# A change to a kernel

A Trainium2 kernel in raw Bass. Each change is traced through the code before it is run; then its result is given, and at the end why.

## The inputs

From the reference program:

~~~python
D_MODEL = 1024
BATCH = 1
SEQ = 256
DEPTH = 2
MEM_LEN = 256
EPS = 1e-6
MIX_WIDTH = D_MODEL
GROUP_WIDTH = MIX_WIDTH // 4
GLA_HEADS = 4
GLA_DV = GROUP_WIDTH // GLA_HEADS
GLA_DK = GLA_DV // 2
GLA_RANK = 16
GLA_TAU = 16.0
GLA_CHUNK = 64
POOL_WINDOWS = (2, 4, 8, 16)
POOL_GROUPS = len(POOL_WINDOWS)
POOL_CG = GROUP_WIDTH // POOL_GROUPS
DSA_HEADS = 4
DSA_DH = GROUP_WIDTH // DSA_HEADS
IDX_HEADS = 8
IDX_DIM = 32
DSA_TOPK_MAX = 256
DSA_QBLOCK = 128
SGU_GROUPS = 4
SGU_CHUNK = 128
SGU_CG = GROUP_WIDTH // SGU_GROUPS
REL_BUCKETS = 32
REL_MAX_DIST = 128
XA_HEADS = 4
XA_DH = 64
D_FF = 2816
N_EXPERTS = 8
TOP_K = 2
D_FF_EXPERT = 3584
IN_SPLITS = (
    GLA_HEADS * GLA_DK, GLA_HEADS * GLA_DK, GROUP_WIDTH, GROUP_WIDTH, GLA_RANK,
    GROUP_WIDTH,
    GROUP_WIDTH, GROUP_WIDTH, GROUP_WIDTH, IDX_HEADS * IDX_DIM, IDX_DIM, IDX_HEADS,
    2 * GROUP_WIDTH,
)
IN_WIDTH = sum(IN_SPLITS)
kernel_name = 'hybrid_parallel_group_block'
F32 = jnp.float32
~~~

The reference program's inputs, by name, type and shape:

~~~text
x: float32 [1, 256, 1024]
mem: float32 [1, 256, 1024]
rel_bias: float32 [32, 4]
final_norm: float32 [1024]
norm_mix: float32 [2, 1024]
w_in: float32 [2, 1024, 2616]
gla_wa2: float32 [2, 16, 128]
gla_ba: float32 [2, 128]
gla_norm: float32 [2, 256]
pool_w: float32 [2, 4, 64, 64]
pool_b: float32 [2, 4, 64]
pool_scale: float32 [2, 256]
sgu_ln_g: float32 [2, 256]
sgu_ln_b: float32 [2, 256]
sgu_w: float32 [2, 4, 128, 128]
sgu_b: float32 [2, 4, 128]
w_out: float32 [2, 1024, 1024]
norm_xa: float32 [2, 1024]
norm_mem: float32 [2, 1024]
xa_wq: float32 [2, 1024, 256]
xa_wkv: float32 [2, 1024, 512]
xa_wo: float32 [2, 256, 1024]
norm_ffn: float32 [2, 1024]
ffn_w1: float32 [1, 1024, 2816]
ffn_w3: float32 [1, 1024, 2816]
ffn_w2: float32 [1, 2816, 1024]
router: float32 [1, 1024, 8]
moe_w1: float32 [1, 8, 1024, 3584]
moe_w3: float32 [1, 8, 1024, 3584]
moe_w2: float32 [1, 8, 3584, 1024]
~~~

## The kernel

This version passes the check below. Parts that the changes do not touch are left out, as marked.

~~~python
import math
from contextlib import ExitStack
import numpy as np
import concourse.bass as bass
from concourse import mybir
P = 128
F32 = mybir.dt.float32
F32R = mybir.dt.float32r
I32 = mybir.dt.int32
U8 = mybir.dt.uint8
ALU = mybir.AluOpType
ACT = mybir.ActivationFunctionType
AX = mybir.AxisListType.X
SEQ, D, DEPTH, MEM = 256, 1024, 2, 256
TT = SEQ // P
KT = D // P
GW = 256
EPS = 1e-6
HEADS = 4
GLA_DK, GLA_DV, GLA_RANK, CHUNK = 32, 64, 16, 64
IDX_HEADS, IDX_DIM, TOPK = 8, 32, 64
DH = 64
WINDOWS = (2, 4, 8, 16)
PAD = 16
N_EXP, FE, FF = 8, 3584, 2816
BUCKETS, MAX_DIST = 32, 128
IN_W = 2616
RING = 7
LAYER_TURNS = 5
JOB_TURNS = 3
FC = 512
NCH = FE // FC
MAX_JOBS = N_EXP + 3
PIECE, NB = 1024, 4
QP = 4096 // PIECE
JOB_UNITS = [(1, 0), (3, 0)] + [x for c in range(1, NCH) for x in ((1, c), (3, c), (2, c - 1))] + [(2, NCH - 1)]
UNIT_OF = {x: u for u, x in enumerate(JOB_UNITS)}
JOB_PIECES = QP * len(JOB_UNITS)
def after(unit):
    return QP * UNIT_OF[unit] + QP - 1 + NB
FFN_TILES = (4, 3, 3, 3, 3, 3, 3)
NEG, MARK, HALF = -3.0e38, -3.4e38, -3.2e38
C_AQ, C_AV, C_AG, C_LR, C_BU = 0, 256, 512, 768, 784
C_CQ, C_CK, C_CV, C_QI, C_KI, C_WI, C_UV = 1040, 1296, 1552, 1808, 2064, 2096, 2104
IN_UNITS = ((C_QI, C_UV), (0, 512), (C_AG, C_BU), (C_CQ, C_CV), (C_CV, C_QI), (C_BU, C_CQ), (C_UV, IN_W))
U_QI, U_A, U_AG, U_CQ, U_CV, U_BU, U_UV = range(7)
U_WKV, U_WOUT, U_WQ, U_WO = 0, 1, 5, 6
WOUT_ORDER = (1, 0, 3, 2)
R_MIX, R_XA, R_MEM, R_FFN, R_BA, R_PB, R_PS, R_SB, N_ROWS = 0, 8, 16, 24, 32, 33, 35, 37, 41
CONST = {}
# ... lines 51 to 55 left out
CONST_W = _at
def shape_constants():
# ... lines 58 to 60 left out
    def put(name, v):
        c[:, CONST[name][0]:CONST[name][1]] = v
# ... lines 63 to 77 left out
    gla = np.ascontiguousarray(np.tile(gla[:, None, :], (1, HEADS, 1)).reshape(P, HEADS * P)).astype(np.float32)
# ... lines 79 to 87 left out
def build(nc, A, out):
    ctx = ExitStack()
    with ctx:
        def sb(name, shape, dt=F32):
            return ctx.enter_context(nc.sbuf_tensor(name, shape, dt))
        def sem(name):
            return ctx.enter_context(nc.semaphore(name))
        ring = sb("ring", [P, RING, 4096])
# ... lines 96 to 98 left out
        base = nc.sbuf_base
        xnT = sb("xnT", [P, KT, SEQ])
        mixT = xnT
        memT = sb("memT", [P, KT, MEM])
        qidx = sb("qidx", [P, 1024])
        qT = sb("qT", [P, 2, SEQ])
        kT = sb("kT", [P, 2, SEQ])
# ... lines 106 to 109 left out
        glab = sb("glab", [P, 512])
        kdec = sb("kdec", [P, 512])
        Sst = sb("Sst", [P, 3, GW])
        bu = sb("bu", [P, 2, PAD + SEQ])
        pw1 = sb("pw1", [P, 2, PAD + SEQ])
        stretch = nc.sbuf_base - base
        def over(name, shape):
            n = 4 * int(np.prod(shape[1:]))
            assert over.at + n <= stretch
            t = nc.alloc_sbuf_tensor_at(name, shape, F32R, offset=base + over.at, align_bytes=32)
            over.at += n
            return t
        over.at = 0
        w_hi, w_lo = over("w_hi", [P, NB, PIECE]), over("w_lo", [P, NB, PIECE])
        xg_hi, xg_lo = over("xg_hi", [P, KT, P]), over("xg_lo", [P, KT, P])
        at_hi, at_lo = over("at_hi", [P, 4, P]), over("at_lo", [P, 4, P])
        pw2 = sb("pw2", [P, 2, PAD + SEQ])
        uvg = sb("uvg", [P, TT, 512])
        bias = sb("bias", [P, HEADS, 256])
        r2 = sb("r2", [P, 2048])
        bc = sb("bc", [P, 3, GW])
        wsT = sb("wsT", [P, 4, P])
        pwbd = sb("pwbd", [P, 2, P])
        wa2 = sb("wa2", [GLA_RANK, P])
        prow = sb("prow", [N_ROWS, P])
        pcol = sb("pcol", [P, N_ROWS])
        routw = sb("routw", [P, KT, N_EXP])
        wis = sb("wis", [P, TT, IDX_HEADS])
        score = sb("score", [P, 2, 256])
        m8 = sb("m8", [P, 8])
        tick = sb("tick", [P, 2])
        zeros = sb("zeros", [P, GW])
        kxT = sb("kxT", [P, 2, MEM])
        vx = sb("vx", [P, 2, GW])
        st = sb("st", [P, 96])
        tabi = sb("tabi", [1, 16], I32)
        jobt = sb("jobt", [P, TT, 2, MAX_JOBS + 1])
        def cc(name, a=0, b=None):
            lo, hi = CONST[name]
            return cst[:, lo + a:hi if b is None else lo + b]
        ident = cc("ident")
        ps = [ctx.enter_context(nc.psum_tensor(f"bank{i}", [P, 512], F32)) for i in range(8)]
        def v3(t, a, b, x):
            return t[:, a:b].rearrange("p (x y) -> p x y", x=x)
        def xT(kt):
            return ps[kt // 2][:, 256 * (kt % 2):256 * (kt % 2) + 256]
# ... lines 156 to 172 left out
        osq = v3(kdec, 0, 512, 2)
        vn = uvg[:, :, 256:512]
        oxT = kT
        f_sil, f_act = v3(glab, 0, 512, 2), v3(kdec, 0, 512, 2)
        xnf = xnT[:, :, :].rearrange("p k m -> p (k m)")
        j_sil = [t[:, :, :].rearrange("p a b -> p (a b)") for t in (kxT, vx)]
        j_act = pw2[:, :, :].rearrange("p a b -> p (a b)")[:, 0:FC]
        yrow = uvg[:, :, :].rearrange("p a b -> p (a b)")
        hot, hotg, hotgT = (bc[:, i, :].rearrange("p (t s) -> p t s", t=2) for i in range(3))
        fnorm = bias[:, :, :].rearrange("p h x -> p (h x)")
# ... lines 183 to 188 left out
        names = """loaded_h loaded_mem loaded_const loaded_par loaded_fnorm bias_rows bias_hank stored v_chain a_chain
            g_chain bias_ps hank_ps bias_done h_upd ss_ready ms_ready rstd_ready xr_ready xT_ps xT_v xT_a
            par_free zeroed wkv_scaled pcol_ps pcol_done wsm_done ws_ps ws_done la_ready ls_ready b_ready
            eb_ready qe_ready r2_zero qbd_done kd_ready att_ps att_done kd_ps kdr_done kv_ps s_ready o_ps osq
            ms_gla r_gla og_done pool_out vms vr vn_done sg_ps od_done pt1_ps pt0_ps pt1_v pt1_a pt0_v pv_ps
            oc_done mt_ps mt_v mt_a xpv_ps ox_done xo_ps xo_done f_h f_s f_a  rlog_ps top_diff top_exp
            sel_ready rank_ps jobs_ready j_h1 j_h3 j_s j_a j_tps j_th j_t j_yps j_yv j_ya j_g j_gps j_gtps j_gh j_gl
            j_gt j_c1 j_cv loaded_nffn hi_ready lo_ready piece_free fin_ms fin_r fin scored dots_ps rel lg p xmx xp xpt_ps xpt_a lg_ps xlg_ps xpt_v""".split()
        S = {n: sem(n) for n in names}
        arrived = [sem(f"arrived{i}") for i in range(RING)]
        slot_free = [sem(f"slot_free{i}") for i in range(RING)]
        GROUPS = ("qi", "ki", "a", "av", "lr", "ag", "logit", "q", "k", "cv", "bu", "uv0", "uv1", "kx", "vx", "y", "xq", "wout", "xout")
        ENDS = {"ki": (U_QI, 0), "av": (U_A, 0), "ag": (U_AG, 0), "k": (U_CQ, 0), "cv": (U_CV, 0), "bu": (U_BU, 0),
# ... lines 202 to 205 left out
        rev = nc.dram_tensor("bias_scratch", (HEADS, 384), F32, kind="Internal")
        block = ctx.enter_context(nc.Block())
        def chain(eng, s):
            n = [0]
            def link(ins):
                n[0] += 1
                ins.then_inc(s, 1)
                eng.wait_ge(s, n[0])
            def restart():
                n[0] = 0
                eng.sem_clear(s)
            return link, restart
        def rows(ap, n):
            return ap.rearrange("(r c) -> r c", c=P)
        @block.sync
        def _(sp):
            sp.dma_start(xr, A["mem"][0].rearrange("(t p) d -> p t d", p=P)).then_inc(S["loaded_mem"], 16)
            sp.dma_start(h[:, :, :], A["x"][0].rearrange("(t p) d -> p t d", p=P)).then_inc(S["loaded_h"], 16)
            sp.dma_start(cst[:, :], consts).then_inc(S["loaded_const"], 16)
            sp.dma_start(uvg[:, 1, :], glam).then_inc(S["loaded_const"], 16)
            sp.dma_start(routw[:, :, :], A["router"][0].rearrange("(k p) e -> p k e", p=P)).then_inc(S["loaded_const"], 16)
            sp.dma_start(gla[0:BUCKETS, 0:384], onehot).then_inc(S["loaded_const"], 16)
            sp.dma_start(kdec[0:BUCKETS, 0:HEADS], A["rel_bias"]).then_inc(S["loaded_const"], 16)
            sp.dma_start(glab[:, 0:P], flip).then_inc(S["loaded_const"], 16)
            with sp.Fori(0, DEPTH) as layer:
                lay = bass.ds(layer, 1)
# ... lines 232 to 251 left out
                def unit(t, s, dst, src):
                    sp.wait_ge(slot_free[s], 1)
                    sp.wait_ge(slot_free[s], turn[t])
                    sp.dma_start(dst, src).then_inc(arrived[s], 16)
# ... lines 256 to 278 left out
            def job_loads(j, e):
                turns = [sp.snap(j * JOB_TURNS + (2 * LAYER_TURNS - 3 + t + 1)) for t in range(JOB_TURNS)]
                ex = bass.ds(e, 1)
                for u, (w, c) in enumerate(JOB_UNITS):
                    slot = ring[:, u % RING, :]
                    sp.wait_ge(slot_free[u % RING], 1)
                    sp.wait_ge(slot_free[u % RING], turns[u // RING])
                    if w == 2:
                        dst, src = v3(slot, 0, 4096, 4), A["moe_w2"][0, ex, FC * c:FC * c + FC, :]
                    else:
                        dst, src = v3(slot, 0, 4096, KT), A[f"moe_w{w}"][0, ex, :, FC * c:FC * c + FC]
                    sp.dma_start(dst, src.rearrange("e (k p) c -> p (e k) c", p=P)).then_inc(arrived[u % RING], 16)
# ... lines 291 to 306 left out
        def _(gp):
            link, restart = chain(gp, S["g_chain"])
            def take_wait():
                link(gp.tensor_tensor(tick[:, 0:1], tick[:, 1:2], tick[:, 1:2], ALU.add))
            link(gp.memset(tick[:, :], 0.0))
            gp.memset(zeros[:, :], 0.0).then_inc(S["zeroed"], 1)
            link(gp.memset(bu[:, :, 0:PAD], 0.0))
            link(gp.memset(pw1[:, :, 0:PAD], 0.0))
            link(gp.memset(pw2[:, :, 0:PAD], 0.0))
            gp.memset(pwbd[:, :, :], 0.0).then_inc(S["par_free"], 1)
            gp.wait_ge(S["zeroed"], 1)
            gp.wait_ge(S["loaded_const"], 96)
            link(gp.tensor_copy(gmask[:, :], uvg[:, 1, :]))
            with gp.Fori(0, DEPTH) as layer:
                L1 = gp.snap(layer + 1)
                first, second = gp.snap(layer * 2 + 1), gp.snap(layer * 2 + 2)
                landed1 = gp.snap(layer * (16 * LAYER_TURNS) + 32)
                restart()
                gp.wait_ge(S["scored"], second)
                take_wait()
                gp.memset(r2[:, :], 0.0).then_inc(S["r2_zero"], 1)
                gp.wait_ge(S["pcol_done"], L1)
                gp.wait_ge(arrived[U_WKV], landed1)
                take_wait()
                for k in range(KT):
                    w = ring[:, U_WKV, 512 * k:512 * k + 512]
                    i = gp.tensor_scalar(w, w, pcol[:, R_MEM + k:R_MEM + k + 1], None, ALU.mult)
                i.then_inc(S["wkv_scaled"], 1)
                gp.wait_ge(g_ev["bu"], L1)
                t1 = slice(PAD, PAD + SEQ)
                def shifted(k):
                    return slice(PAD - k, PAD + SEQ - k)
                inv = v3(cc("inv"), 0, 512, 2)
                def mean_less_self(src, p0, m):
                    link(gp.tensor_tensor(src[p0:p0 + 64, m, t1], src[p0:p0 + 64, m, t1], inv[p0:p0 + 64, m, :],
                                          ALU.mult))
                    return gp.tensor_tensor(bu[p0:p0 + 64, m, t1], src[p0:p0 + 64, m, t1], bu[p0:p0 + 64, m, t1],
                                            ALU.subtract)
                link(gp.tensor_tensor(pw1[:, :, t1], bu[:, :, t1], bu[:, :, shifted(1)], ALU.add))
                link(gp.tensor_tensor(pw2[:, :, t1], pw1[:, :, t1], pw1[:, :, shifted(2)], ALU.add))
                link(mean_less_self(pw1, 0, 0))
                link(mean_less_self(pw2, 64, 0))
                link(gp.tensor_tensor(pw1[:, 1, t1], pw2[:, 1, t1], pw2[:, 1, shifted(4)], ALU.add))
                link(gp.tensor_tensor(pw2[:, 1, t1], pw1[:, 1, t1], pw1[:, 1, shifted(8)], ALU.add))
                link(mean_less_self(pw1, 0, 1))
                mean_less_self(pw2, 64, 1).then_inc(S["pool_out"], 1)
                gp.wait_ge(S["pool_out"], L1)
        @block.scalar
        def _(act):
            link, restart = chain(act, S["a_chain"])
            def norm(src, junk, n, g0):
                link(act.activation(junk, src[:, 0, :], ACT.Square, accum_out=ss[:, 0:1]))
                act.activation(junk, src[:, 1, :], ACT.Square, accum_out=ss[:, 1:2]).then_inc(S["ss_ready"], 1)
                act.wait_ge(S["ms_ready"], n)
                act.activation(rs, ms, ACT.Sqrt).then_inc(S["rstd_ready"], 1)
                act.wait_ge(S["xT_ps"], n)
                dst = memT if g0 is None else xnT
                for kt in range(KT // 2, KT):
                    i = act.activation(dst[:, kt, :], xT(kt), ACT.Copy,
                                       scale=1.0 if g0 is None else pcol[:, g0 + kt:g0 + kt + 1])
                i.then_inc(S["xT_a"], 1)
# ... lines 368 to 379 left out
            with act.Fori(0, DEPTH) as layer:
# ... lines 381 to 383 left out
                def group(name):
                    act.wait_ge(g_ps[name], ended[ENDS[name][1]] if name in ENDS else L1)
# ... lines 386 to 388 left out
                def out_of(name, dst, src, func=ACT.Copy):
                    group(name)
                    act.activation(dst, src, func).then_inc(g_ev[name], 1)
# ... lines 392 to 465 left out
                for t in range(TT):
                    act.wait_ge(S["xpt_ps"], second if t else first)
                    act.activation(pT_x[t][:, 4:8, :], v3(ps[5 + 2 * t], 0, 512, 4), ACT.Copy)\
                       .then_inc(S["xpt_a"], 1)
                act.wait_ge(S["h_upd"], hv[2])
                norm(h, r2[:, 0:1024], nv[2], R_FFN)
                with act.If(layer < 1):
                    for f in range(FF // P):
                        act.wait_ge(S["f_h"], f + 1)
                        act.activation(f_sil[:, f % 2, :], ps[f % 2][:, 0:256], ACT.Silu).then_inc(S["f_s"], 1)
            act.wait_ge(S["top_diff"], 1)
            act.activation(s_e, s_d, ACT.Exp).then_inc(S["top_exp"], 1)
            act.wait_ge(S["jobs_ready"], 1)
            n_jobs = act.value_load(tabi[0:1, 0:1], min_val=N_EXP, max_val=MAX_JOBS)
            def gather_hi(n):
                act.wait_ge(S["j_gps"], n)
                for b in range(2):
                    i = act.activation(xg_hi[:, 4 * b:4 * b + 4, :], v3(ps[2 + b], 0, 512, 4), ACT.Copy)
                i.then_inc(S["j_gh"], 1)
            def yrow_out(n):
                act.wait_ge(S["j_yps"], n)
                act.activation(yrow[:, 512:1024], ps[7][:, :], ACT.Copy).then_inc(S["j_ya"], 1)
            def transposed(n):
                act.wait_ge(S["j_tps"], n)
                act.activation(at_hi[:, :, :], v3(ps[4], 0, 512, 4), ACT.Copy).then_inc(S["j_th"], 1)
            gather_hi(1)
            with act.Fori(0, n_jobs) as j:
                cn = [act.snap(j * NCH + (c + 1)) for c in range(NCH)]
                j1, j2, pieces = act.snap(j + 1), act.snap(j + 2), act.snap(j * JOB_PIECES)
                landed = [act.snap(j * (16 * JOB_TURNS) + 16 * (2 * LAYER_TURNS - 3 + t + 1)) for t in range(JOB_TURNS)]
                for i in range(JOB_PIECES):
                    if i == NB - 1:
                        yrow_out(j1)
                    for c in range(NCH):
                        if i == after((1, c)):
                            act.wait_ge(S["j_h1"], cn[c])
                            act.activation(j_sil[c % 2], ps[2 * (c % 2)][:, :], ACT.Silu).then_inc(S["j_s"], 1)
                        if c < NCH - 1 and i == after((1, c + 1)) + 1:
                            transposed(cn[c])
# ... lines 505 to 517 left out
        def _(dve):
            link, restart = chain(dve, S["v_chain"])
            mult, add, sub, amax, amin = ALU.mult, ALU.add, ALU.subtract, ALU.max, ALU.min
            def inverse_mean(dst, src, n):
                link(dve.tensor_scalar(dst, src, 1.0 / n, EPS, mult, add))
                return dve.reciprocal(dst, dst)
            def norm(src, n, g0):
                dve.wait_ge(S["ss_ready"], n)
                inverse_mean(ms, ss, D).then_inc(S["ms_ready"], 1)
                dve.wait_ge(S["rstd_ready"], n)
                for t in range(TT):
                    i = dve.tensor_scalar(xr[:, t, :], src[:, t, :], rs[:, t:t + 1], None, mult)
                i.then_inc(S["xr_ready"], 1)
                dve.wait_ge(S["xT_ps"], n)
                dst = memT if g0 is None else xnT
                for kt in range(KT // 2):
                    i = dve.tensor_scalar(dst[:, kt, :], xT(kt),
                                          1.0 if g0 is None else pcol[:, g0 + kt:g0 + kt + 1], None, mult)
                i.then_inc(S["xT_v"], 1)
            def add_rows(banks):
                for k, b in enumerate(banks):
                    dst = h[:, k // 2, 512 * (k % 2):512 * (k % 2) + 512]
                    i = dve.tensor_tensor(dst, dst, ps[b][:, :], add)
                return i
# ... lines 542 to 545 left out
            with dve.Fori(0, DEPTH) as layer:
# ... lines 547 to 549 left out
                def group(name):
                    dve.wait_ge(g_ps[name], ended[ENDS[name][1]] if name in ENDS else L1)
# ... lines 552 to 554 left out
                def out_of(name, dst, src):
                    group(name)
                    dve.tensor_copy(dst, src).then_inc(g_ev[name], 1)
# ... lines 558 to 677 left out
                dve.tensor_copy(mixT[:, 4:6, :], v3(ps[5], 0, 512, 2)).then_inc(S["mt_v"], 1)
# ... lines 679 to 695 left out
                for t in range(TT):
                    i = dve.tensor_tensor(v3(oc[:, t, :], 0, 256, 4), v3(ps[2 * t], 0, 256, 4),
                                          s_rec[:, 4 * t:4 * t + 4].unsqueeze(2).broadcast_to([P, 4, DH]), mult)
                i.then_inc(S["ox_done"], 1)
                dve.wait_ge(S["xo_ps"], L1)
                dve.tensor_copy(oxT[:, :, :], v3(ps[1], 0, 512, 2)).then_inc(S["xo_done"], 1)
                group("xout")
                add_rows((4, 5, 6, 7)).then_inc(S["h_upd"], 1)
                dve.wait_ge(S["h_upd"], nv[1])
                norm(h, nv[2], R_FFN)
                with dve.If(layer < 1):
                    for f in range(FF // P):
                        dve.wait_ge(S["f_s"], f + 1)
                        dve.tensor_tensor(f_act[:, f % 2, :], f_sil[:, f % 2, :], ps[f % 2][:, 256:512], mult)\
                           .then_inc(S["f_a"], 1)
                    dve.wait_ge(slot_free[RING - 1], LAYER_TURNS + 1)
                    add_rows((4, 5, 6, 7)).then_inc(S["h_upd"], 1)
                    dve.wait_ge(S["h_upd"], 4)
            restart()
            scf = score[:, :, :].rearrange("p a b -> p (a b)")
            def r3(i):
                return v3(scf, 16 * i, 16 * i + 16, 2)
            lg, eq, k1, lg2, k2, sel, gate, pos, tmp = (r3(i) for i in range(9))
            best = [scf[:, 160 + 2 * i:162 + 2 * i] for i in range(4)]
            def rep(v):
                return v.unsqueeze(2).broadcast_to([P, TT, N_EXP])
            def per_tile(v):
                return v.unsqueeze(1).broadcast_to([P, TT, N_EXP])
            dve.wait_ge(S["rlog_ps"], 1)
            link(dve.tensor_copy(lg, v3(ps[4], 0, 16, 2)))
            def first_best(src, top, first, hot1):
                link(dve.tensor_reduce(top, src, AX, amax))
                link(dve.tensor_tensor(eq, src, rep(top), ALU.is_equal))
                link(dve.tensor_tensor(eq, eq, per_tile(cc("erev")), mult))
                link(dve.tensor_reduce(first, eq, AX, amax))
                link(dve.tensor_tensor(hot1, eq, rep(first), ALU.is_equal))
# ... lines 732 to 734 left out
            dve.tensor_tensor(s_d, best[2], best[0], sub).then_inc(S["top_diff"], 1)
# ... lines 736 to 768 left out
            def slots_of(dst, j, gated):
                for t in range(TT):
                    i = dve.tensor_scalar(dst[:, t, :], cc("iota"), jobt[:, t, 0, bass.ds(j, 1)],
                                          jobt[:, t, 1, bass.ds(j, 1)] if gated else None,
                                          ALU.is_equal, mult if gated else ALU.bypass)
                return i
            def gather_lo(n):
                dve.wait_ge(S["j_gh"], n)
                for b in range(2):
                    i = dve.tensor_tensor(xg_lo[:, 4 * b:4 * b + 4, :], v3(ps[2 + b], 0, 512, 4),
                                          xg_hi[:, 4 * b:4 * b + 4, :], sub)
                i.then_inc(S["j_gl"], 1)
            def yrow_out(n):
                dve.wait_ge(S["j_yps"], n)
                dve.tensor_copy(yrow[:, 0:512], ps[6][:, :]).then_inc(S["j_yv"], 1)
            def transposed(n):
                dve.wait_ge(S["j_th"], n)
                dve.tensor_tensor(at_lo[:, :, :], v3(ps[4], 0, 512, 4), at_hi[:, :, :], sub).then_inc(S["j_t"], 1)
            def combined(n):
                dve.wait_ge(S["j_c1"], n)
                add_rows((4, 5, 6, 7)).then_inc(S["j_cv"], 1)
            dve.wait_ge(S["loaded_nffn"], 16)
            for t in range(TT):
                dve.tensor_tensor(xr[:, t, :], xr[:, t, :], yrow, mult)
            slots_of(hot, 0, False).then_inc(S["j_g"], 1)
            dve.memset(hotgT, 0.0).then_inc(S["j_gt"], 1)
            gather_lo(1)
            with dve.Fori(0, n_jobs) as j:
                cn = [dve.snap(j * NCH + (c + 1)) for c in range(NCH)]
                j1, j2, pieces = dve.snap(j + 1), dve.snap(j + 2), dve.snap(j * JOB_PIECES)
                for i in range(JOB_PIECES):
                    if i == NB - 1:
                        yrow_out(j1)
                    for c in range(NCH):
                        if i == after((3, c)):
                            dve.wait_ge(S["j_s"], cn[c])
                            dve.wait_ge(S["j_h3"], cn[c])
                            dve.tensor_tensor(j_act, j_sil[c % 2], ps[2 * (c % 2) + 1][:, :], mult).then_inc(S["j_a"], 1)
                        if c < NCH - 1 and i == after((1, c + 1)) + 1:
                            transposed(cn[c])
# ... lines 809 to 836 left out
        def _(pe):
            mm = pe.matmul
            def transposes(n):
                pe.wait_ge(S["xr_ready"], n)
                for kt in range(KT):
                    for t in range(TT):
                        c0 = 256 * (kt % 2) + P * t
                        i = pe.transpose(ps[kt // 2][:, c0:c0 + P], xr[:, t, P * kt:P * kt + P], ident)
                i.then_inc(S["xT_ps"], 1)
                pe.wait_ge(S["xT_v"], n)
                pe.wait_ge(S["xT_a"], n)
            def on_features(dst, w, src=xnT):
                for k in range(KT):
                    i = mm(dst, w[:, k, :], src[:, k, :], start=k == 0, stop=k == KT - 1)
                return i
            def on_tokens(dst, w, t, src=xnT):
                for k in range(KT):
                    i = mm(dst, src[:, k, P * t:P * t + P], w[:, k, :], start=k == 0, stop=k == KT - 1)
                return i
            pe.wait_ge(S["loaded_const"], 96)
            for s in range(RING):
                pe.sem_inc(slot_free[s], 1)
            transposes(1)
            mm(ps[4][0:HEADS, 0:384], kdec[0:BUCKETS, 0:HEADS], gla[0:BUCKETS, 0:384], start=True, stop=True)\
                .then_inc(S["bias_ps"], 1)
            pe.wait_ge(S["bias_hank"], 16)
# ... lines 863 to 866 left out
            with pe.Fori(0, DEPTH) as layer:
# ... lines 868 to 872 left out
                def w_in(u):
                    lo, hi = IN_UNITS[u]
                    return v3(ring[:, u, :], 0, KT * (hi - lo), KT)
# ... lines 876 to 892 left out
                def dots(t, n):
                    for hh in range(IDX_HEADS):
                        r0 = 32 * (hh % 4)
                        c0 = 256 * (hh // 4)
                        i = mm(ps[hh % 4][:, c0:c0 + n], qiT[r0:r0 + 32, hh // 4, P * t:P * t + P],
                               kiT[r0:r0 + 32, 0:n], start=True, stop=True, tile_position=(r0, 0))
                    return i
# ... lines 900 to 996 left out
                def attend(t, n, keys, banks, name):
                    for hh in range(HEADS):
                        r0 = 64 * (hh % 2)
                        c0 = n * (hh // 2)
                        i = mm(ps[banks + hh % 2][:, c0:c0 + n], qT[r0:r0 + 64, hh // 2, P * t:P * t + P],
                               keys[r0:r0 + 64, hh // 2, 0:n], start=True, stop=True)
                    i.then_inc(S[name], 1)
                def values(dst, pT, vals, t, tiles):
                    for hh in range(HEADS):
                        for k in range(tiles):
                            i = mm(dst[:, 64 * hh:64 * hh + 64], pT[:, tiles * hh + k, :],
                                   vals[:, k, 64 * hh:64 * hh + 64], start=k == 0, stop=k == tiles - 1)
                    return i
# ... lines 1010 to 1028 left out
                def transpose_rows(bank, src):
                    for k in range(2):
                        for t in range(TT):
                            c0 = 256 * k + P * t
                            i = pe.transpose(ps[bank][:, c0:c0 + P], src[:, t, P * k:P * k + P], ident)
                    return i
# ... lines 1035 to 1078 left out
                transpose_rows(1, oc).then_inc(S["xo_ps"], 1)
                pe.wait_ge(S["xo_done"], L1)
                pe.wait_ge(arrived[U_WO], landed[1])
                w = v3(ring[:, U_WO, :], 0, 2048, 2)
                for t in range(TT):
# ... lines 1084 to 1087 left out
                i.then_inc(g_ps["xout"], 1)
                transposes(nv[2])
                with pe.If(layer < 1):
                    def down(f, slot, k, frees):
                        pe.wait_ge(S["f_a"], f + 1)
                        w2 = ring[:, slot, k * D:k * D + D]
                        for q in range(4):
                            i = mm(ps[4 + q][:, :], f_act[:, f % 2, P * (q // 2):P * (q // 2) + P],
                                   w2[:, 512 * (q % 2):512 * (q % 2) + 512], start=f == 0, stop=f == FF // P - 1)
                            if q < len(frees):
                                i.then_inc(slot_free[frees[q]], 1)
                        return i
                    f = 0
                    before = None
                    for c, n in enumerate(FFN_TILES):
                        u1, u3, u2 = 3 * c, 3 * c + 1, 3 * c + 2
                        for k in range(n):
                            for w, u in enumerate((u1, u3)):
                                if k == 0:
                                    pe.wait_ge(arrived[u % RING], landed[2 + u // RING])
                                wt = v3(ring[:, u % RING, :], 0, KT * n * P, KT)
                                i = on_features(ps[f % 2][:, 256 * w:256 * w + 256], wt[:, :, P * k:P * k + P])
                            i.then_inc(S["f_h"], 1)
                            frees = (u1 % RING, u3 % RING) if k == n - 1 else ()
                            if before is not None:
                                bf, bslot, bk, blast = before
                                i = down(bf, bslot, bk, frees)
                                if blast:
                                    i.then_inc(slot_free[bslot], 1)
                            if k == 0:
                                pe.wait_ge(arrived[u2 % RING], landed[2 + u2 // RING])
                            before = (f, u2 % RING, k, k == n - 1)
                            f += 1
                    down(before[0], before[1], before[2], ()).then_inc(slot_free[before[1]], 1)
            for t in range(TT):
                i = on_tokens(ps[4][:, 8 * t:8 * t + 8], routw, t)
            i.then_inc(S["rlog_ps"], 1)
            pe.wait_ge(S["sel_ready"], 1)
            sel = score[:, :, :].rearrange("p a b -> p (a b)")[:, 80:96]
# ... lines 1127 to 1130 left out
            mm(ps[5][:, 16:24], ones, sel[:, 0:8], start=True, stop=False)
            mm(ps[5][:, 16:24], ones, sel[:, 8:16], start=False, stop=True).then_inc(S["rank_ps"], 1)
            pe.wait_ge(S["jobs_ready"], 1)
            n_jobs = pe.value_load(tabi[0:1, 0:1], min_val=N_EXP, max_val=MAX_JOBS)
            def gather(n):
                pe.wait_ge(S["j_g"], n)
                for kt in range(KT):
                    for t in range(TT):
                        i = mm(ps[2 + kt // 4][:, P * (kt % 4):P * (kt % 4) + P], xr[:, t, P * kt:P * kt + P],
                               hot[:, t, :], start=t == 0, stop=t == TT - 1)
                i.then_inc(S["j_gps"], 1)
# ... lines 1142 to 1146 left out
            def combine(n):
                pe.wait_ge(S["j_gt"], n)
                for half, ready in ((0, "j_yv"), (1, "j_ya")):
                    pe.wait_ge(S[ready], n)
                    for t in range(TT):
                        i = mm(ps[4 + 2 * t + half][:, :], hotgT[:, t, :], yrow[:, 512 * half:512 * half + 512],
                               start=True, stop=True)
                i.then_inc(S["j_c1"], 1)
            for _ in range(NB - 1):
                pe.sem_inc(S["piece_free"], 1)
            with pe.Fori(0, n_jobs) as j:
                cn = [pe.snap(j * NCH + (c + 1)) for c in range(NCH)]
                j1, j2, pieces = pe.snap(j + 1), pe.snap(j + 2), pe.snap(j * JOB_PIECES)
                def products(w, c):
                    u = UNIT_OF[w, c]
                    for q in range(QP):
                        i = QP * u + q
                        pe.wait_ge(S["lo_ready"], pieces + (i + 1))
                        hi, lo = w_hi[:, i % NB, :], w_lo[:, i % NB, :]
                        steps = []
                        for part in range(2):
                            if w == 2:
                                dst, xh, xl = ps[6 + part], at_hi[:, q, :], at_lo[:, q, :]
                                opens, closes = c == 0 and q == 0, c == NCH - 1 and q == QP - 1
                            else:
                                k = 2 * q + part
                                dst, xh, xl = ps[2 * (c % 2) + (w == 3)], xg_hi[:, k, :], xg_lo[:, k, :]
                                opens, closes = k == 0, k == KT - 1
                            wh, wl = hi[:, FC * part:FC * part + FC], lo[:, FC * part:FC * part + FC]
                            steps += [(dst, xh, wh, opens, False), (dst, xl, wh, False, False), (dst, xh, wl, False, closes)]
                        for n, (dst, x, y, opens, closes) in enumerate(steps):
                            ins = mm(dst[:, :], x, y, start=opens, stop=closes)
                            if n == 0:
                                ins.then_inc(S["piece_free"], 1)
                            elif n == 1 and q == QP - 1:
                                ins.then_inc(slot_free[u % RING], 1)
                    return ins
                def transpose_act(c):
                    pe.wait_ge(S["j_a"], cn[c])
                    for f in range(4):
                        i = pe.transpose(ps[4][:, P * f:P * f + P], j_act[:, P * f:P * f + P], ident)
                    i.then_inc(S["j_tps"], 1)
                pe.wait_ge(S["j_gl"], j1)
                products(1, 0).then_inc(S["j_h1"], 1)
                products(3, 0).then_inc(S["j_h3"], 1)
# ... lines 1192 to 1208 left out
INPUTS = ("x", "mem", "rel_bias", "final_norm", "norm_mix", "w_in", "gla_wa2", "gla_ba", "gla_norm", "pool_w", "pool_b",
          "pool_scale", "sgu_ln_g", "sgu_ln_b", "sgu_w", "sgu_b", "w_out", "norm_xa", "norm_mem", "xa_wq", "xa_wkv",
          "xa_wo", "norm_ffn", "ffn_w1", "ffn_w3", "ffn_w2", "router", "moe_w1", "moe_w3", "moe_w2")
def kernel(**inputs):
# ... lines 1213 to 1220 left out
    aps = {name: nc.dram_tensor(f"in_{name}", a.shape, _mybir.dt.from_np(a.dtype), kind="ExternalInput").ap()
           for name, a in arrays.items()}
    out = nc.dram_tensor("out", arrays["x"].shape, _mybir.dt.from_np(arrays["x"].dtype), kind="ExternalOutput").ap()
# ... lines 1224 to 1227 left out
~~~

## The check

Each version is built for the chip and then run in the instruction-level simulator with its race detector on. The run must end, and the outputs must be finite and agree with the reference within bounds. A version can fail by a data race, a semaphore race, a deadlock, NaN or inf, wrong values, a read of memory that it has not written, or a refusal by the build. The simulator fills memory that was never written with NaN and refuses most reads of bytes that still belong to an earlier tile.

## Change 1, to the kernel above

~~~diff
--- before.py
+++ after.py
@@ -36,9 +36,11 @@
 JOB_UNITS = [(1, 0), (3, 0)] + [x for c in range(1, NCH) for x in ((1, c), (3, c), (2, c - 1))] + [(2, NCH - 1)]
 UNIT_OF = {x: u for u, x in enumerate(JOB_UNITS)}
 JOB_PIECES = QP * len(JOB_UNITS)
+FFN_TILES = (4, 3, 3, 3, 3, 3, 3)
+FFN_PIECES = [x for f in range(FF // P) for x in ((1, f), (3, f), (2, f - 1)) if x[1] >= 0] + [(2, FF // P - 1)]
+FFN_WHERE = [(c, k, n) for c, n in enumerate(FFN_TILES) for k in range(n)]
 def after(unit):
     return QP * UNIT_OF[unit] + QP - 1 + NB
-FFN_TILES = (4, 3, 3, 3, 3, 3, 3)
 NEG, MARK, HALF = -3.0e38, -3.4e38, -3.2e38
 C_AQ, C_AV, C_AG, C_LR, C_BU = 0, 256, 512, 768, 784
 C_CQ, C_CK, C_CV, C_QI, C_KI, C_WI, C_UV = 1040, 1296, 1552, 1808, 2064, 2096, 2104
@@ -99,7 +101,6 @@
         base = nc.sbuf_base
         xnT = sb("xnT", [P, KT, SEQ])
         mixT = xnT
-        memT = sb("memT", [P, KT, MEM])
         qidx = sb("qidx", [P, 1024])
         qT = sb("qT", [P, 2, SEQ])
         kT = sb("kT", [P, 2, SEQ])
@@ -110,22 +111,30 @@
         glab = sb("glab", [P, 512])
         kdec = sb("kdec", [P, 512])
         Sst = sb("Sst", [P, 3, GW])
+        kxT = sb("kxT", [P, 2, MEM])
+        vx = sb("vx", [P, 2, GW])
         bu = sb("bu", [P, 2, PAD + SEQ])
         pw1 = sb("pw1", [P, 2, PAD + SEQ])
+        pw2 = sb("pw2", [P, 2, PAD + SEQ])
+        to_mem = nc.sbuf_base - base
+        memT = sb("memT", [P, KT, MEM])
         stretch = nc.sbuf_base - base
         def over(name, shape):
             n = 4 * int(np.prod(shape[1:]))
-            assert over.at + n <= stretch
+            assert over.at + n <= over.end
             t = nc.alloc_sbuf_tensor_at(name, shape, F32R, offset=base + over.at, align_bytes=32)
             over.at += n
             return t
-        over.at = 0
+        over.at, over.end = 0, stretch
         w_hi, w_lo = over("w_hi", [P, NB, PIECE]), over("w_lo", [P, NB, PIECE])
         xg_hi, xg_lo = over("xg_hi", [P, KT, P]), over("xg_lo", [P, KT, P])
         at_hi, at_lo = over("at_hi", [P, 4, P]), over("at_lo", [P, 4, P])
-        pw2 = sb("pw2", [P, 2, PAD + SEQ])
+        assert over.at <= stretch - 4096
+        over.at, over.end = 8 * NB * PIECE, to_mem
+        x_lo, fa_hi = over("x_lo", [P, KT, SEQ]), over("fa_hi", [P, 2, SEQ])
         uvg = sb("uvg", [P, TT, 512])
         bias = sb("bias", [P, HEADS, 256])
+        r2_at = nc.sbuf_base
         r2 = sb("r2", [P, 2048])
         bc = sb("bc", [P, 3, GW])
         wsT = sb("wsT", [P, 4, P])
@@ -135,15 +144,16 @@
         pcol = sb("pcol", [P, N_ROWS])
         routw = sb("routw", [P, KT, N_EXP])
         wis = sb("wis", [P, TT, IDX_HEADS])
+        score_at = nc.sbuf_base
         score = sb("score", [P, 2, 256])
         m8 = sb("m8", [P, 8])
         tick = sb("tick", [P, 2])
         zeros = sb("zeros", [P, GW])
-        kxT = sb("kxT", [P, 2, MEM])
-        vx = sb("vx", [P, 2, GW])
         st = sb("st", [P, 96])
         tabi = sb("tabi", [1, 16], I32)
         jobt = sb("jobt", [P, TT, 2, MAX_JOBS + 1])
+        x_hi = nc.alloc_sbuf_tensor_at("x_hi", [P, KT, SEQ], F32R, offset=r2_at, align_bytes=32)
+        fa_lo = nc.alloc_sbuf_tensor_at("fa_lo", [P, 2, SEQ], F32R, offset=score_at, align_bytes=32)
         def cc(name, a=0, b=None):
             lo, hi = CONST[name]
             return cst[:, lo + a:hi if b is None else lo + b]
@@ -173,10 +183,10 @@
         osq = v3(kdec, 0, 512, 2)
         vn = uvg[:, :, 256:512]
         oxT = kT
-        f_sil, f_act = v3(glab, 0, 512, 2), v3(kdec, 0, 512, 2)
+        f_sil = v3(uvg[:, 1, :], 0, 512, 2)
         xnf = xnT[:, :, :].rearrange("p k m -> p (k m)")
-        j_sil = [t[:, :, :].rearrange("p a b -> p (a b)") for t in (kxT, vx)]
-        j_act = pw2[:, :, :].rearrange("p a b -> p (a b)")[:, 0:FC]
+        j_sil = [memT[:, 4 + 2 * i:6 + 2 * i, :].rearrange("p a b -> p (a b)") for i in range(2)]
+        j_act = wsT[:, :, :].rearrange("p a b -> p (a b)")
         yrow = uvg[:, :, :].rearrange("p a b -> p (a b)")
         hot, hotg, hotgT = (bc[:, i, :].rearrange("p (t s) -> p t s", t=2) for i in range(3))
         fnorm = bias[:, :, :].rearrange("p h x -> p (h x)")
@@ -191,7 +201,7 @@
             par_free zeroed wkv_scaled pcol_ps pcol_done wsm_done ws_ps ws_done la_ready ls_ready b_ready
             eb_ready qe_ready r2_zero qbd_done kd_ready att_ps att_done kd_ps kdr_done kv_ps s_ready o_ps osq
             ms_gla r_gla og_done pool_out vms vr vn_done sg_ps od_done pt1_ps pt0_ps pt1_v pt1_a pt0_v pv_ps
-            oc_done mt_ps mt_v mt_a xpv_ps ox_done xo_ps xo_done f_h f_s f_a  rlog_ps top_diff top_exp
+            oc_done mt_ps mt_v mt_a xpv_ps ox_done xo_ps xo_done f_y f_x f_xh f_h f_s f_a  rlog_ps top_diff top_exp
             sel_ready rank_ps jobs_ready j_h1 j_h3 j_s j_a j_tps j_th j_t j_yps j_yv j_ya j_g j_gps j_gtps j_gh j_gl
             j_gt j_c1 j_cv loaded_nffn hi_ready lo_ready piece_free fin_ms fin_r fin scored dots_ps rel lg p xmx xp xpt_ps xpt_a lg_ps xlg_ps xpt_v""".split()
         S = {n: sem(n) for n in names}
@@ -217,6 +227,15 @@
             return link, restart
         def rows(ap, n):
             return ap.rearrange("(r c) -> r c", c=P)
+        def ffn_piece(i):
+            w, f = FFN_PIECES[i]
+            c, k, n = FFN_WHERE[f]
+            u = 3 * c + (0, 2, 1)[w - 1]
+            slot = ring[:, u % RING, :]
+            weights = slot[:, k * D:k * D + D] if w == 2 else v3(slot, 0, KT * n * P, KT)[:, :, P * k:P * k + P]
+            return u, k == 0, k == n - 1, weights
+        def as_piece(w, buf):
+            return buf if w == 2 else v3(buf, 0, PIECE, KT)
         @block.sync
         def _(sp):
             sp.dma_start(xr, A["mem"][0].rearrange("(t p) d -> p t d", p=P)).then_inc(S["loaded_mem"], 16)
@@ -310,9 +329,6 @@
                 link(gp.tensor_tensor(tick[:, 0:1], tick[:, 1:2], tick[:, 1:2], ALU.add))
             link(gp.memset(tick[:, :], 0.0))
             gp.memset(zeros[:, :], 0.0).then_inc(S["zeroed"], 1)
-            link(gp.memset(bu[:, :, 0:PAD], 0.0))
-            link(gp.memset(pw1[:, :, 0:PAD], 0.0))
-            link(gp.memset(pw2[:, :, 0:PAD], 0.0))
             gp.memset(pwbd[:, :, :], 0.0).then_inc(S["par_free"], 1)
             gp.wait_ge(S["zeroed"], 1)
             gp.wait_ge(S["loaded_const"], 96)
@@ -325,6 +341,8 @@
                 gp.wait_ge(S["scored"], second)
                 take_wait()
                 gp.memset(r2[:, :], 0.0).then_inc(S["r2_zero"], 1)
+                for t in (bu, pw1, pw2):
+                    link(gp.memset(t[:, :, 0:PAD], 0.0))
                 gp.wait_ge(S["pcol_done"], L1)
                 gp.wait_ge(arrived[U_WKV], landed1)
                 take_wait()
@@ -470,9 +488,22 @@
                 act.wait_ge(S["h_upd"], hv[2])
                 norm(h, r2[:, 0:1024], nv[2], R_FFN)
                 with act.If(layer < 1):
-                    for f in range(FF // P):
+                    act.wait_ge(S["xT_v"], 4)
+                    act.wait_ge(S["xT_a"], 4)
+                    act.activation(x_hi[:, :, :], xnT[:, :, :], ACT.Copy).then_inc(S["f_xh"], 1)
+                    act.wait_ge(S["f_x"], 1)
+                    def silu(f):
                         act.wait_ge(S["f_h"], f + 1)
                         act.activation(f_sil[:, f % 2, :], ps[f % 2][:, 0:256], ACT.Silu).then_inc(S["f_s"], 1)
+                    for i, (w, _) in enumerate(FFN_PIECES):
+                        if i >= NB and FFN_PIECES[i - NB][0] == 3:
+                            silu(FFN_PIECES[i - NB][1])
+                        u, begins, _, weights = ffn_piece(i)
+                        if begins:
+                            act.wait_ge(arrived[u % RING], 16 * (3 + u // RING))
+                        act.wait_ge(S["piece_free"], i + 1)
+                        act.activation(as_piece(w, w_hi[:, i % NB, :]), weights, ACT.Copy).then_inc(S["hi_ready"], 1)
+                    silu(FF // P - 1)
             act.wait_ge(S["top_diff"], 1)
             act.activation(s_e, s_d, ACT.Exp).then_inc(S["top_exp"], 1)
             act.wait_ge(S["jobs_ready"], 1)
@@ -491,7 +522,7 @@
             gather_hi(1)
             with act.Fori(0, n_jobs) as j:
                 cn = [act.snap(j * NCH + (c + 1)) for c in range(NCH)]
-                j1, j2, pieces = act.snap(j + 1), act.snap(j + 2), act.snap(j * JOB_PIECES)
+                j1, j2, pieces = act.snap(j + 1), act.snap(j + 2), act.snap(j * JOB_PIECES + len(FFN_PIECES))
                 landed = [act.snap(j * (16 * JOB_TURNS) + 16 * (2 * LAYER_TURNS - 3 + t + 1)) for t in range(JOB_TURNS)]
                 for i in range(JOB_PIECES):
                     if i == NB - 1:
@@ -704,11 +735,23 @@
                 dve.wait_ge(S["h_upd"], nv[1])
                 norm(h, nv[2], R_FFN)
                 with dve.If(layer < 1):
-                    for f in range(FF // P):
+                    dve.wait_ge(S["xT_v"], 4)
+                    dve.wait_ge(S["f_xh"], 1)
+                    dve.tensor_tensor(x_lo[:, :, :], xnT[:, :, :], x_hi[:, :, :], sub).then_inc(S["f_x"], 1)
+                    def hidden(f):
                         dve.wait_ge(S["f_s"], f + 1)
-                        dve.tensor_tensor(f_act[:, f % 2, :], f_sil[:, f % 2, :], ps[f % 2][:, 256:512], mult)\
-                           .then_inc(S["f_a"], 1)
-                    dve.wait_ge(slot_free[RING - 1], LAYER_TURNS + 1)
+                        link(dve.tensor_tensor(f_sil[:, f % 2, :], f_sil[:, f % 2, :], ps[f % 2][:, 256:512], mult))
+                        link(dve.tensor_copy(fa_hi[:, f % 2, :], f_sil[:, f % 2, :]))
+                        dve.tensor_tensor(fa_lo[:, f % 2, :], f_sil[:, f % 2, :], fa_hi[:, f % 2, :], sub)                           .then_inc(S["f_a"], 1)
+                    for i, (w, _) in enumerate(FFN_PIECES):
+                        if i >= NB and FFN_PIECES[i - NB][0] == 3:
+                            hidden(FFN_PIECES[i - NB][1])
+                        _, _, _, weights = ffn_piece(i)
+                        dve.wait_ge(S["hi_ready"], i + 1)
+                        dve.tensor_tensor(as_piece(w, w_lo[:, i % NB, :]), weights, as_piece(w, w_hi[:, i % NB, :]), sub)\
+                           .then_inc(S["lo_ready"], 1)
+                    hidden(FF // P - 1)
+                    dve.wait_ge(S["f_y"], 1)
                     add_rows((4, 5, 6, 7)).then_inc(S["h_upd"], 1)
                     dve.wait_ge(S["h_upd"], 4)
             restart()
@@ -795,7 +838,7 @@
             gather_lo(1)
             with dve.Fori(0, n_jobs) as j:
                 cn = [dve.snap(j * NCH + (c + 1)) for c in range(NCH)]
-                j1, j2, pieces = dve.snap(j + 1), dve.snap(j + 2), dve.snap(j * JOB_PIECES)
+                j1, j2, pieces = dve.snap(j + 1), dve.snap(j + 2), dve.snap(j * JOB_PIECES + len(FFN_PIECES))
                 for i in range(JOB_PIECES):
                     if i == NB - 1:
                         yrow_out(j1)
@@ -856,6 +899,19 @@
             pe.wait_ge(S["loaded_const"], 96)
             for s in range(RING):
                 pe.sem_inc(slot_free[s], 1)
+            for _ in range(NB - 1):
+                pe.sem_inc(S["piece_free"], 1)
+            def split_products(i, steps, ends):
+                n = 0
+                for dst, xh, xl, wh, wl, opens, closes in steps:
+                    for x, y in ((xh, wh), (xl, wh), (xh, wl)):
+                        ins = mm(dst, x, y, start=opens and n % 3 == 0, stop=closes and n % 3 == 2)
+                        if n == 0:
+                            ins.then_inc(S["piece_free"], 1)
+                        elif n == 1 and ends is not None:
+                            ins.then_inc(slot_free[ends], 1)
+                        n += 1
+                return ins
             transposes(1)
             mm(ps[4][0:HEADS, 0:384], kdec[0:BUCKETS, 0:HEADS], gla[0:BUCKETS, 0:384], start=True, stop=True)\
                 .then_inc(S["bias_ps"], 1)
@@ -1088,37 +1144,27 @@
                 i.then_inc(g_ps["xout"], 1)
                 transposes(nv[2])
                 with pe.If(layer < 1):
-                    def down(f, slot, k, frees):
-                        pe.wait_ge(S["f_a"], f + 1)
-                        w2 = ring[:, slot, k * D:k * D + D]
-                        for q in range(4):
-                            i = mm(ps[4 + q][:, :], f_act[:, f % 2, P * (q // 2):P * (q // 2) + P],
-                                   w2[:, 512 * (q % 2):512 * (q % 2) + 512], start=f == 0, stop=f == FF // P - 1)
-                            if q < len(frees):
-                                i.then_inc(slot_free[frees[q]], 1)
-                        return i
-                    f = 0
-                    before = None
-                    for c, n in enumerate(FFN_TILES):
-                        u1, u3, u2 = 3 * c, 3 * c + 1, 3 * c + 2
-                        for k in range(n):
-                            for w, u in enumerate((u1, u3)):
-                                if k == 0:
-                                    pe.wait_ge(arrived[u % RING], landed[2 + u // RING])
-                                wt = v3(ring[:, u % RING, :], 0, KT * n * P, KT)
-                                i = on_features(ps[f % 2][:, 256 * w:256 * w + 256], wt[:, :, P * k:P * k + P])
-                            i.then_inc(S["f_h"], 1)
-                            frees = (u1 % RING, u3 % RING) if k == n - 1 else ()
-                            if before is not None:
-                                bf, bslot, bk, blast = before
-                                i = down(bf, bslot, bk, frees)
-                                if blast:
-                                    i.then_inc(slot_free[bslot], 1)
-                            if k == 0:
-                                pe.wait_ge(arrived[u2 % RING], landed[2 + u2 // RING])
-                            before = (f, u2 % RING, k, k == n - 1)
-                            f += 1
-                    down(before[0], before[1], before[2], ()).then_inc(slot_free[before[1]], 1)
+                    for i, (w, f) in enumerate(FFN_PIECES):
+                        u, _, ends, _ = ffn_piece(i)
+                        if w == 2:
+                            pe.wait_ge(S["f_a"], f + 1)
+                        pe.wait_ge(S["lo_ready"], i + 1)
+                        wh, wl = as_piece(w, w_hi[:, i % NB, :]), as_piece(w, w_lo[:, i % NB, :])
+                        steps = []
+                        if w == 2:
+                            for q in range(4):
+                                tok, col = slice(P * (q // 2), P * (q // 2) + P), slice(512 * (q % 2), 512 * (q % 2) + 512)
+                                steps.append((ps[4 + q][:, :], fa_hi[:, f % 2, tok], fa_lo[:, f % 2, tok],
+                                              wh[:, col], wl[:, col], f == 0, f == FF // P - 1))
+                        else:
+                            dst = ps[f % 2][:, 0:256] if w == 1 else ps[f % 2][:, 256:512]
+                            for k in range(KT):
+                                steps.append((dst, wh[:, k, :], wl[:, k, :], x_hi[:, k, :], x_lo[:, k, :],
+                                              k == 0, k == KT - 1))
+                        ins = split_products(i, steps, u % RING if ends else None)
+                        if w == 3:
+                            ins.then_inc(S["f_h"], 1)
+                    ins.then_inc(S["f_y"], 1)
             for t in range(TT):
                 i = on_tokens(ps[4][:, 8 * t:8 * t + 8], routw, t)
             i.then_inc(S["rlog_ps"], 1)
@@ -1152,11 +1198,9 @@
                         i = mm(ps[4 + 2 * t + half][:, :], hotgT[:, t, :], yrow[:, 512 * half:512 * half + 512],
                                start=True, stop=True)
                 i.then_inc(S["j_c1"], 1)
-            for _ in range(NB - 1):
-                pe.sem_inc(S["piece_free"], 1)
             with pe.Fori(0, n_jobs) as j:
                 cn = [pe.snap(j * NCH + (c + 1)) for c in range(NCH)]
-                j1, j2, pieces = pe.snap(j + 1), pe.snap(j + 2), pe.snap(j * JOB_PIECES)
+                j1, j2, pieces = pe.snap(j + 1), pe.snap(j + 2), pe.snap(j * JOB_PIECES + len(FFN_PIECES))
                 def products(w, c):
                     u = UNIT_OF[w, c]
                     for q in range(QP):
@@ -1172,14 +1216,9 @@
                                 k = 2 * q + part
                                 dst, xh, xl = ps[2 * (c % 2) + (w == 3)], xg_hi[:, k, :], xg_lo[:, k, :]
                                 opens, closes = k == 0, k == KT - 1
-                            wh, wl = hi[:, FC * part:FC * part + FC], lo[:, FC * part:FC * part + FC]
-                            steps += [(dst, xh, wh, opens, False), (dst, xl, wh, False, False), (dst, xh, wl, False, closes)]
-                        for n, (dst, x, y, opens, closes) in enumerate(steps):
-                            ins = mm(dst[:, :], x, y, start=opens, stop=closes)
-                            if n == 0:
-                                ins.then_inc(S["piece_free"], 1)
-                            elif n == 1 and q == QP - 1:
-                                ins.then_inc(slot_free[u % RING], 1)
+                            cols = slice(FC * part, FC * part + FC)
+                            steps.append((dst[:, :], xh, xl, hi[:, cols], lo[:, cols], opens, closes))
+                        ins = split_products(i, steps, u % RING if q == QP - 1 else None)
                     return ins
                 def transpose_act(c):
                     pe.wait_ge(S["j_a"], cn[c])
~~~

### Trace

1. Hunks in order.
 - `FFN_PIECES` lists the 66 weight pieces; `FFN_WHERE` maps f to (tile, k, n).
 - `memT` moves to the end of the stretch; `kxT`, `vx`, `pw2` move into it; `to_mem` marks memT's start.
 - `x_lo`, `fa_hi` sit at byte 32768 of the stretch; `x_hi` lies over `r2`, `fa_lo` over `score`.
 - `f_sil` becomes `uvg[:, 1, :]`, `j_sil` the last 4 KiB of memT, `j_act` becomes `wsT`.
 - New semaphores: `f_y f_x f_xh`.
 - Pad memsets of bu, pw1, pw2 move into the GpSimd layer loop.
 - ScalarE, VectorE and TensorE rewrite the dense FFN as hi/lo split products through w_hi/w_lo.
 - `pieces` gains 66; the three `piece_free` increments move to the start; `split_products` serves both phases.

2. Do the overlays fit? Let L be the bytes of the tensors left out inside the stretch (lines 106 to 109). The old stretch was xnT 8192 + memT 8192 + qidx 4096 + qT 2048 + kT 2048 + L + glab 2048 + kdec 2048 + Sst 3072 + bu 2176 + pw1 2176 = 36096 + L. It held 45056 bytes of overlays, so L >= 8960. New `to_mem` = 34176 + L >= 43136, while `x_lo` and `fa_hi` end at 32768 + 8192 + 2048 = 43008. New stretch - 4096 = 38272 + L >= 47232, above 45056. Both asserts hold, and memT is untouched by the dense FFN. Total space is unchanged.
 `x_hi` is 8192 bytes, exactly r2; `fa_lo` is 2048, exactly score. Everything just before r2 is a multiple of 32 bytes; pcol's 164 bytes before score matter only if the allocator does not align, which is not printed.

3. What in the stretch must survive layer 0's FFN, now that it is overwritten inside the loop?
 - memT, computed once: protected by step 2.
 - Pads of bu/pw1/pw2: `for t in (bu, pw1, pw2): link(gp.memset(t[:, :, 0:PAD], 0.0))` reruns each layer before the first `shifted` read. In layer 1 it follows `gp.wait_ge(S["scored"], second)`, behind layer 1's TensorE work and so behind all FFN reads.
 - kxT, vx, qT, kT: evicted per layer through their groups.
 - gmask, copied once before the loop: its allocation is left out, so no finding rests on it.

4. Is xnT clobbered too early? w_hi[0] covers bytes 0 to 4096, which is xnT. ScalarE waits `xT_v` 4 and `xT_a` 4, copies x_hi, increments `f_xh`, then waits `f_x`. VectorE waits `f_xh`, writes x_lo from xnT and x_hi, and increments `f_x`. Only then comes piece 0. The norm count is 1 for mem and 2, 3, 4 in layer 0, so 4 is right. TensorE finished with xr before `xT_ps` 4, and ScalarE waited on that in `norm`, so r2 can be replaced even if xr lives there. x_lo lands on the kxT/vx/bu region, whose TensorE readers precede `transposes(nv[2])`.

5. Indices. Pieces run (1,0), (3,0), (1,1), (3,1), (2,0), (1,2), ... and end (3,21) = 63, (2,20) = 64, (2,21) = 65. `(0, 2, 1)[w - 1]` gives units 3c, 3c+2, 3c+1 for w = 1, 2, 3, matching the old u1, u2, u3. The arrival threshold `16 * (3 + u // RING)` is 48 for unit 0 and 80 for unit 20, the old landed[2] to landed[4]. Each unit frees its slot once, on the second matmul of its last piece; TensorE has waited `lo_ready` by then, which follows both ring readers. The count per slot is as before, and the loader's order is unchanged.

6. Piece buffers. ScalarE at piece i waits `piece_free >= i + 1`; with 3 initial increments that needs pieces 0..i-3 begun. A begun piece's first matmul completing means the earlier one is finished, since the Trainium skill says matmuls start and complete in program order. So piece i-4, the last user of i % 4, is done. w_lo follows through `hi_ready`.
 Does 66 % 4 = 2 break the rotation into MoE? Job piece 0 uses buffer 0, last used by FFN piece 64, while its wait for 67 proves only pieces up to 62 done. However VectorE waited `f_y`, on the very last FFN matmul, and then `h_upd` 4; ScalarE waits for that in layer 1. The order exists elsewhere. Job piece 4 waits for 71, so 66 and 67 have begun and 66 is done. JOB_PIECES = 84 is divisible by 4.

7. Deadlock? First trip: ScalarE does pieces 0 to 4, where piece 4 needs 2 begun. At i = 5 `silu(0)` needs `f_h` 1, from TensorE piece 1. VectorE gives lo 0 to 4, then `hidden(0)`. TensorE piece 4 = (2,0) waits `f_a` 1, which comes from that `hidden(0)`, needing nothing later.
 Middle: (3,f) = 3f and (2,f) = 3f + 4; silu and hidden come just before piece 3f + 4. Last: (3,21) = 63 would trigger at 67, so the trailing `silu(21)` and `hidden(21)` run exactly once, and TensorE piece 65 waits `f_a` 22. No cycle.

8. PSUM and buffer reuse in the FFN. (1,f+2) rewrites ps[f % 2] after (2,f), which waited `f_a` f+1, behind both ScalarE's and VectorE's reads. The w = 3 start flag clears has_written bits over the whole bank, but the w = 1 group there has ended. Banks 4 to 7 each hold one group, opened only at f == 0. f_sil[f % 2] is rewritten after `f_h` f+3, behind (2,f)'s wait. fa_hi[f % 2] is rewritten after `f_s` f+3, behind (2,f)'s matmuls.

9. Values. For w = 1 or 3 the three products are wh·x_hi, wl·x_hi, wh·x_lo, with weights stationary [P,128] and x moving [P,256]. For w = 2, fa is stationary and the piece's 512 columns move. Flags use n % 3, so start is on the first product of the first step and stop on the third of the last. All operands are F32R. `hidden` is chained with `link` between dependent VectorE operations, as the skill's warning on same-engine read-after-write demands.

10. Chains. The new VectorE links sit inside `If(layer < 1)`, with no later link in the body. The restart at the top of that body falls in left-out lines; a `restart()` follows the loop. GpSimd's `restart()` is printed, and the pad memsets are each awaited. Pad bytes and the bu eviction columns do not overlap.

11. Removed waits. VectorE's `slot_free[RING - 1]` wait is replaced by `f_y`, on the final matmul. TensorE's `arrived` waits are replaced by ScalarE's; TensorE no longer reads the ring here, and VectorE reads it after `hi_ready`.

12. MoE names. `j_sil` is [P,512] in memT[4:8], clear of at_lo by the assert and dead after layer 1. `j_act` is wsT, [P,512] F32, whose last use is layer 1's gating unit. Semaphores total 156.

13. Forecast: no fault is found on the printed lines. The riskiest access is ScalarE's w_hi[0] over xnT inside the loop, closed by `act.wait_ge(S["f_x"], 1)`. What remains open is once-written data such as gmask in unseen stretch tensors. A pass is the likelier result.

Verdict before the run: it passes the check (chance of passing: 77 in 100).

### Result

The version passed the check.

## Why change 1 passed

A near version failed with a data race:

~~~text
RaceCondition: Single-core race (core 0)
READ(xnT) without proper synchronization with prior op WRITE(xnT) which is DVE instruction #173, but this READ is only synchronized with DVE instructions through #172.
Prior Instruction I-1867 : DVE TensorScalarPtr wait:S[xT_ps]>=R[DVE_tmp_1857] out=[dt.float32@xnT_set:[[2048, 128], [1, 256]]] in=[dt.float32@bank0_set:[[512, 128], [1, 256]], dt.float32@pcol_set+24:[[41, 128], [1, 1]]] op0=AluOpType.mult reverse0=False op1=AluOpType.bypass reverse1=False apply_transpose=False is_tensor_scalar_addr=False is_scalar_tensor_tensor=False is_tensor_tensor_scan=False negate_second_output=False 
[cut]
~~~

From that version to this one (the hunks that bear on the fault; one other is left out):

~~~diff
--- before.py
+++ after.py
@@ -489,11 +489,14 @@
                 norm(h, r2[:, 0:1024], nv[2], R_FFN)
                 with act.If(layer < 1):
+                    act.wait_ge(S["xT_v"], 4)
+                    act.wait_ge(S["xT_a"], 4)
                     act.activation(x_hi[:, :, :], xnT[:, :, :], ACT.Copy).then_inc(S["f_xh"], 1)
                     act.wait_ge(S["f_x"], 1)
+                    def silu(f):
+                        act.wait_ge(S["f_h"], f + 1)
+                        act.activation(f_sil[:, f % 2, :], ps[f % 2][:, 0:256], ACT.Silu).then_inc(S["f_s"], 1)
                     for i, (w, _) in enumerate(FFN_PIECES):
                         if i >= NB and FFN_PIECES[i - NB][0] == 3:
-                            f = FFN_PIECES[i - NB][1]
-                            act.wait_ge(S["f_h"], f + 1)
-                            act.activation(f_sil[:, f % 2, :], ps[f % 2][:, 0:256], ACT.Silu).then_inc(S["f_s"], 1)
+                            silu(FFN_PIECES[i - NB][1])
                         u, begins, _, weights = ffn_piece(i)
                         if begins:
@@ -732,18 +736,20 @@
                 norm(h, nv[2], R_FFN)
                 with dve.If(layer < 1):
+                    dve.wait_ge(S["xT_v"], 4)
                     dve.wait_ge(S["f_xh"], 1)
                     dve.tensor_tensor(x_lo[:, :, :], xnT[:, :, :], x_hi[:, :, :], sub).then_inc(S["f_x"], 1)
+                    def hidden(f):
+                        dve.wait_ge(S["f_s"], f + 1)
+                        link(dve.tensor_tensor(f_sil[:, f % 2, :], f_sil[:, f % 2, :], ps[f % 2][:, 256:512], mult))
+                        link(dve.tensor_copy(fa_hi[:, f % 2, :], f_sil[:, f % 2, :]))
+                        dve.tensor_tensor(fa_lo[:, f % 2, :], f_sil[:, f % 2, :], fa_hi[:, f % 2, :], sub)                           .then_inc(S["f_a"], 1)
                     for i, (w, _) in enumerate(FFN_PIECES):
                         if i >= NB and FFN_PIECES[i - NB][0] == 3:
-                            f = FFN_PIECES[i - NB][1]
-                            dve.wait_ge(S["f_s"], f + 1)
-                            link(dve.tensor_tensor(f_sil[:, f % 2, :], f_sil[:, f % 2, :], ps[f % 2][:, 256:512], mult))
-                            link(dve.tensor_copy(fa_hi[:, f % 2, :], f_sil[:, f % 2, :]))
-                            dve.tensor_tensor(fa_lo[:, f % 2, :], f_sil[:, f % 2, :], fa_hi[:, f % 2, :], sub)\
-                               .then_inc(S["f_a"], 1)
+                            hidden(FFN_PIECES[i - NB][1])
                         _, _, _, weights = ffn_piece(i)
                         dve.wait_ge(S["hi_ready"], i + 1)
                         dve.tensor_tensor(as_piece(w, w_lo[:, i % NB, :]), weights, as_piece(w, w_hi[:, i % NB, :]), sub)\
                            .then_inc(S["lo_ready"], 1)
+                    hidden(FF // P - 1)
                     dve.wait_ge(S["f_y"], 1)
                     add_rows((4, 5, 6, 7)).then_inc(S["h_upd"], 1)
~~~

The likeliest break is the handover of `xnT`. Its first half is written by VectorE and its second by ScalarE, and the new FFN reads all of it at once into `x_hi` and `x_lo`. In `norm`, ScalarE's last wait is for `xT_ps`. That wait reaches back through TensorE to VectorE's `xr_ready` increment, not to the four `tensor_scalar` writes that follow `dve.wait_ge(S["xT_ps"], n)`.

The message fits. The unordered write is a VectorE `mult` from bank0 and `pcol_set+24` (`R_FFN`, kt = 0), #173, and the read is ordered only through #172, which is likely the `xr_ready` instruction. The message is cut before the reader; it is likely `act.activation(x_hi[:, :, :], xnT[:, :, :], ACT.Copy)`, with VectorE's `x_lo` read exposed too.

Of the lines that differ, those that bear on this race are `act.wait_ge(S["xT_v"], 4)`, `act.wait_ge(S["xT_a"], 4)` and `dve.wait_ge(S["xT_v"], 4)`; 4 is layer 0's third norm after the one for mem. The rule, from the message, is that a read must be ordered after the write itself. The Trainium skill adds that VectorE's drain does not make a same-engine read-after-write safe.

The near version also lacked `hidden(FF // P - 1)`, so TensorE's wait for `f_a` 22 could not be met (not run).

On a chip. No chip run of this version is shown, and a pass in the simulator leaves that open.

The trace in hindsight. The forecast was right. Step 4 decided it: it quotes the `xT_v` 4 and `xT_a` 4 waits before the `x_hi` copy and recounts the 4. Step 7's trailing `silu(21)` and `hidden(21)` close the other gap of the near version. Recounted: 66 pieces, 43008 against 43136 bytes, 45056 against 47232, and the wait for 67 proving pieces through 62 done.

Step 13 ranks `w_hi[0]` over `xnT` as riskiest, while the near run failed at a read of `xnT`, not at that write.

Resting on left-out lines: where `x_lo` lands (step 4, L unprinted), `landed` (step 5), the top-of-body restart (step 10), wsT's last use (step 12). The pass settles for the simulator the doubts on gmask and on `score` alignment.

To carry over. When a new instruction reads a whole tensor whose halves two engines write, check that it is ordered after both writers' completion, its own engine's included. A wait on an earlier link of the chain, such as `xT_ps`, does not cover the later writes.
